# A change to a kernel

A Trainium2 kernel in Tile for eight cores. Each change is traced through the code before it is run; then its result is given, and at the end why.

## The inputs

From the reference program:

~~~python
D_MODEL = 1024
BATCH = 1
SEQ = 256
DEPTH = 1
D_MIX = D_MODEL
D_LRU = D_MIX // 2
N_LRU_BLOCKS = 8
LRU_BLOCK = D_LRU // N_LRU_BLOCKS
CONV_WIDTH = 4
RG_C = 8.0
N_HEADS = 8
HEAD_DIM = (D_MIX - D_LRU) // N_HEADS
D_ATTN = N_HEADS * HEAD_DIM
ROT_DIM = HEAD_DIM // 4
ROPE_THETA = 500000.0
MOBA_BLOCK = 256
MOBA_TOPK = 3
Q_CHUNK = 8
MEM_LEN = 256
N_XHEADS = 4
XHEAD_DIM = D_MODEL // N_XHEADS
N_GROUPS = 4
EXPERTS_PER_GROUP = 8
N_EXPERTS = N_GROUPS * EXPERTS_PER_GROUP
EXPERT_TOPK = 2
D_FF_EXPERT = D_MODEL // 2
MOE_ROWS = 128
D_IN = 2 * D_LRU + 3 * D_ATTN
EPS = 1e-6
kernel_name = 'hymba_rglru_moba_hmoe_block'
~~~

The reference program's inputs, by name, type and shape, before any split over the cores:

~~~text
x: bfloat16 [1, 256, 1024]
mem: bfloat16 [1, 256, 1024]
norm_mix: bfloat16 [1, 1024]
w_in: bfloat16 [1, 1024, 2560]
conv_w: bfloat16 [1, 4, 512]
conv_b: bfloat16 [1, 512]
w_rg: bfloat16 [1, 8, 64, 64]
b_rg: bfloat16 [1, 512]
w_ig: bfloat16 [1, 8, 64, 64]
b_ig: bfloat16 [1, 512]
lru_lambda: bfloat16 [1, 512]
norm_lru_out: bfloat16 [1, 512]
norm_attn_out: bfloat16 [1, 512]
w_out: bfloat16 [1, 1024, 1024]
norm_cross: bfloat16 [1, 1024]
norm_mem: bfloat16 [1, 1024]
w_xq: bfloat16 [1, 1024, 1024]
w_xkv: bfloat16 [1, 1024, 2048]
w_xo: bfloat16 [1, 1024, 1024]
norm_ffn: bfloat16 [1, 1024]
w_router_group: bfloat16 [1, 1024, 4]
b_router_group: bfloat16 [1, 4]
w_router_expert: bfloat16 [1, 1024, 32]
b_router_expert: bfloat16 [1, 32]
w_gate_up: bfloat16 [1, 32, 1024, 1024]
w_down: bfloat16 [1, 32, 512, 1024]
norm_final: bfloat16 [1024]
~~~

## The kernel

This version passes the check below. Parts that the changes do not touch are left out, as marked.

~~~python
import numpy as np
import concourse.bass as bass
from concourse import mybir
from concourse.masks import make_identity
BF = mybir.dt.bfloat16
F16 = mybir.dt.float16
F32 = mybir.dt.float32
AF = mybir.ActivationFunctionType
OP = mybir.AluOpType
AX = mybir.AxisListType
EPS = 1e-6
ALL = ("core_a", "core_b", "hbm")
HEAD = ("core_a", "core_b")
CAP = 32
N0, N1, N2, N3 = 17, 8, 7, 7
def input_shard_spec():
    return {
        "conv_w": (None, None, ALL),
        "conv_b": (None, ALL),
        "w_rg": (None, ALL, None, None),
        "b_rg": (None, ALL),
        "w_ig": (None, ALL, None, None),
# ... lines 23 to 36 left out
    }
def _rope_tables():
    inv = 500000.0 ** (-np.arange(0, 16, 2, dtype=np.float32) / 16)
    ang = np.arange(256, dtype=np.float32)[:, None] * inv[None, :].astype(np.float32)
    c, s = np.cos(ang).T, np.sin(ang).T
    return np.concatenate([np.concatenate([c, c], 0), np.concatenate([-s, s], 0)], 1).astype(np.float32)
def kernel(tc, ins, outs):
    nc = tc.nc
    G8 = [list(range(8))]
    act, ts, tt, stt = nc.scalar.activation, nc.vector.tensor_scalar, nc.vector.tensor_tensor, nc.vector.scalar_tensor_tensor
    def dep(inst, on):
        tc.add_manual_dep(inst.ins, on.ins.name, mybir.DependencyInfo(mybir.DependencyClass.Sync, mybir.DependencyReason.DATA), reason="pace")
    def order(inst, on):
        tc.add_manual_dep(inst.ins, on.ins.name, mybir.DependencyInfo(mybir.DependencyClass.NoSync, mybir.DependencyReason.SCHED_ONLY), reason="order")
    ENG = {mybir.EngineType.PE, mybir.EngineType.Activation, mybir.EngineType.DVE, mybir.EngineType.SP}
    with tc.manual_schedule(engines=ENG), tc.tile_pool(name="sb", bufs=1) as sb, tc.tile_pool(name="psum", bufs=6, space=bass.MemoryType.PSUM) as pp, tc.tile_pool(name="psum2", bufs=2, space=bass.MemoryType.PSUM) as pp2:
        SHARE = {'R3': 't1', 'wk': 't1', 'wv': 't2', 'R5': 't2', 'xs': 't3', 'P6': 't3', 'xh': 't4', 'R6': 't4', 'P6b': 't8', 'R6b': 't1', 'xl': 't5', 'R2': 't5', 'mT': 't6', 'R7': 't6', 'mL': 't7', 'ot': 't7', 'W': 't8', 'P2': 't8', 'rope': 't9', 's1': 't9', 'rc': 't10', 'yb': 't10', 'junk2': 't10', 'junk3': 't9', 'dgx': 't20', 'dgm': 't20', 'Wsw': 't11', 'xsel': 't11', 'xp': 't12', 'hs': 't12', 'hb': 't13', 'r1': 't13', 'hT': 't14', 'r2': 't14', 'O': 't15', 'qT': 't15', 'kT': 't16', 'h2gT': 't16', 'wo': 't17', 'R4': 't17', 'ysq': 't18', 'h1gT': 't18'}
        def T(shape, dt, name):
            return sb.tile(shape, dt, name=name, tag=SHARE.get(name, name))
        def PS(dt=F32):
            return pp.tile([128, 512 if dt == F32 else 1024], dt, tag="ps", name="ps")
        def PK(dt=F32):
            return pp2.tile([128, 512 if dt == F32 else 1024], dt, tag="pk", name="pk")
        class InOrder:
            last = None
            def __getattr__(self, name):
                def call(*a, **k):
                    i = getattr(nc.gpsimd, name)(*a, **k)
                    if InOrder.last is not None:
                        order(i, InOrder.last)
                    InOrder.last = i
                    return i
                return call
        gp = InOrder()
        epst = T([128, 1], F32, "epst")
        nc.vector.memset(epst[:], EPS)
        xs = T([128, 2, 1024], BF, "xs")
        xv = ins["x"][0].rearrange("(h p) d -> p h d", p=128)
# ... lines 75 to 78 left out
        epst2 = T([128, 1], F32, "epst2")
        act(epst2[:], epst[:], AF.Square)
        pid = nc.sync.partition_id()
        onesb = T([128, 512], BF, "onesb")
        nc.vector.memset(onesb[:], 1.0)
        pls = pld = gp.dma_start
        ptt, pts = gp.tensor_tensor, gp.tensor_scalar
        lam = T([64, 1], BF, "lam")
        pls(out=lam[:], in_=ins["lru_lambda"][0].rearrange("(c o) -> c o", o=1))
        def ident(t):
            gp.memset(t[:], 0.0)
            gp.affine_select(out=t[:], in_=t[:], compare_op=OP.not_equal, fill=1.0, base=0, pattern=[[-1, 128]], channel_multiplier=1)
        idb = T([128, 128], BF, "idb")
        ident(idb)
        id32 = T([128, 128], F32, "id32")
        ident(id32)
        nhalf = T([128, 8], F32, "nhalf")
        gp.memset(nhalf[:], -0.5)
        prow = T([8, 128], BF, "prow")
        nc.vector.memset(prow[:], 0.0)
        W = T([128, 8, 320], BF, "W")
        i_w = []
        wj = ins["w_in"][0].rearrange("(p k) (j c) -> p (k j) c", p=128, j=5)
        for k in (0, 2, 4, 6):
            i_w.append(nc.sync.dma_start(out=W[:, k:k + 2].rearrange("p k (j c) -> p (k j) c", j=5), in_=wj[:, 5 * k:5 * k + 10, bass.ds(pid * 64, 64)]))
        wrib = T([64, 128], BF, "wrib")
        pls(out=wrib[:, 0:64], in_=ins["w_rg"][0, 0])
        pls(out=wrib[:, 64:128], in_=ins["w_ig"][0, 0])
        gmm = T([128, 8], BF, "gmm")
        pls(out=prow[6:7, 64:128], in_=ins["b_ig"][0:1, :])
        pls(out=prow[7:8, 0:64], in_=ins["norm_lru_out"][0:1, :])
        pls(out=prow[7:8, 64:128], in_=ins["norm_attn_out"][0:1, :])
        rope = T([128, 512], F32, "rope")
        rt = nc.inline_tensor(_rope_tables(), name="ropetab")
        nc.vector.memset(rope[:, 0:256], 1.0)
        nc.vector.memset(rope[:, 256:512], 0.0)
        nc.sync.dma_start(out=rope[0:16, :], in_=rt[:, :])
        nc.sync.dma_start(out=rope[64:80, :], in_=rt[:, :])
        nc.sync.dma_start(out=prow[0:4, 0:64], in_=ins["conv_w"][0])
        nc.sync.dma_start(out=prow[4:5, 0:64], in_=ins["conv_b"][0:1, :])
        nc.sync.dma_start(out=prow[6:7, 0:64], in_=ins["b_rg"][0:1, :])
        prow2 = T([2, 128], BF, "prow2")
        wr = T([128, 36], BF, "wr")
# ... lines 122 to 124 left out
        mh = pid % 2
        ms = T([128, 2, 1024], BF, "ms")
        wk = T([128, 8, 256], BF, "wk")
        wv = T([128, 8, 256], BF, "wv")
# ... lines 129 to 135 left out
        wxov = ins["w_xo"][0].rearrange("(k p) c -> p k c", p=128)
        bulk = [(ms[:, 0], ins["mem"][0, bass.ds(mh * 128, 128), :]), (ms[:, 1], ins["mem"][0, bass.ds(128 - mh * 128, 128), :])]
        bulk += [(wk[:, k:k + 4], kvv[:, k:k + 4, bass.ds(hd, 256)]) for k in (0, 4)]
        bulk += [(wv[:, k:k + 4], kvv[:, k:k + 4, bass.ds(hd + 1024, 256)]) for k in (0, 4)]
# ... lines 140 to 155 left out
        bulk = iter(bulk)
        def load(n, after=None):
            for j in range(n):
                x = next(bulk, None)
                if x is None:
                    return
                d = nc.sync.dma_start(out=x[0], in_=x[1])
                if after is not None and j == 0:
                    dep(d, after)
                dep(d, prev[-4])
                prev.append(d)
        load(N0)
        ones32 = T([128, 128], F32, "ones32")
        nc.vector.memset(ones32[:], 1.0)
        Wsw = T([128, 8, 128], BF, "Wsw")
        nc.vector.memset(Wsw[:], 0.0)
        xp = T([64, 259], F32, "xp")
        nc.vector.memset(xp[:, 0:3], 0.0)
        P1f = T([128, 264], F32, "P1")
        P1 = P1f[:].bitcast(BF)
        nc.vector.memset(P1f[:, 256:264], 0.0)
        pidv = nc.vector.partition_id()
        def rsqrt(out, ss, n, cols, tmp):
            gp.tensor_scalar(tmp, ss, 1.0 / n, EPS, OP.mult, OP.add)
            gp.tensor_tensor(out, tmp, nhalf[:, 0:cols], OP.pow)
        def warm(n, src, ncol=512):
            w = PK()
            for _ in range(n):
                nc.tensor.matmul(w[:, 0:ncol], onesb[:, 0:128], src, start=True, stop=True)
        warm(5, onesb[:])
        gmix32 = T([128, 8], F32, "gmix32")
        nc.vector.tensor_copy(gmix32[:], gmr[:])
        junk = T([128, 1024], BF, "junk")
        junk2 = T([128, 1024], BF, "junk2")
        ssx = T([128, 4], F32, "ssx")
        rsx = T([128, 2], F32, "rsx")
        e1 = T([64, 12], F32, "e1")
        xh = T([128, 8, 256], BF, "xh")
        xl = T([128, 8, 256], BF, "xl")
        dgx = T([128, 2, 128], F32, "dgx")
        act(junk[:], xs[:, 0], AF.Square, accum_out=ssx[:, 0:1])
        stt(junk2[:], xs[:, 1], 1.0, xs[:, 1], OP.mult, OP.mult, accum_out=ssx[:, 1:2])
        def wswap(k):
            for b in (0, 64):
                gp.tensor_copy(Wsw[:, k, b:b + 8], W[:, k, 128 + b + 8:128 + b + 16])
                gp.tensor_copy(Wsw[:, k, b + 8:b + 16], W[:, k, 128 + b:128 + b + 8])
        rsqrt(rsx[:], ssx[:, 0:2], 1024, 2, ssx[:, 2:4])
        for h in range(2):
            pts(dgx[:, h], id32[:], rsx[:, h:h + 1], None, OP.mult)
        wswap(slice(0, 4))
        pld(out=gmm[:], in_=ins["norm_mem"][0].rearrange("(p k) -> p k", p=128))
        wswap(slice(4, 8))
        def split2(pt, k2, g32, hi, lo):
            for k in (k2, k2 + 1):
                act(hi[:, k], pt[:, 256 * (k - k2):256 * (k - k2) + 256], AF.Copy, scale=g32[:, k:k + 1])
            for k in (k2, k2 + 1):
                stt(lo[:, k], pt[:, 256 * (k - k2):256 * (k - k2) + 256], g32[:, k:k + 1], hi[:, k], OP.mult, OP.subtract)
        def tpose2(src, k2):
            pt = PS(BF)
            for k in range(2):
                for h in range(2):
                    nc.tensor.transpose(pt[:, 256 * k + 128 * h:256 * k + 128 * h + 128], src[:, h].rearrange("p (d k) -> p k d", k=8)[:, k2 + k], idb[:])
            return pt
        xpt = [PS(BF) for _ in range(4)]
        for h in range(2):
            for k in range(8):
                nc.tensor.transpose(xpt[k // 2][:, 256 * (k % 2) + 128 * h:256 * (k % 2) + 128 * h + 128], xs[:, h].rearrange("p (d k) -> p k d", k=8)[:, k], idb[:])
        for k in range(0, 8, 2):
            split2(xpt[k // 2], k, gmix32, xh, xl)
            if k == 0:
                stt(e1[:, 8:9], lam[:], -1.0, lam[:], OP.mult, OP.min)
            if k == 4:
                act(e1[:, 1:2], e1[:, 8:9], AF.Exp)
        p_lru, p_qk, p_sw, p_v = PS(), PS(), PS(), PS()
        bcx, p_pr = PK(), PK(BF)
        def proj1(dst, wt, k):
            for i, a in enumerate((xh, xl)):
                nc.tensor.matmul(dst[:, 0:256], wt, a[:, k], start=(k == 0 and i == 0), stop=(k == 7 and i == 1))
        for k in range(8):
            proj1(p_lru, W[:, k, 0:128], k)
            if k % 2:
                proj1(p_qk, W[:, k // 2, 128:256], k // 2)
            if k == 6:
                nc.tensor.matmul(bcx[:, 0:256], ones32[:], dgx[:].rearrange("p h t -> p (h t)"), start=True, stop=True)
        nc.tensor.transpose(p_pr[:, 0:8], prow[:], idb[0:8, 0:8])
        for k in range(4, 8):
            proj1(p_qk, W[:, k, 128:256], k)
        for k in range(8):
            proj1(p_sw, Wsw[:, k], k)
        rbc = T([128, 256], F32, "rbc")
        act(rbc[:], bcx[:, 0:256], AF.Copy)
        rc = T([128, 512], F32, "rc")
        r1 = T([128, 256], F32, "r1")
        r2 = T([128, 256], F32, "r2")
        ptt(rc[:, 256:512], rope[:, 256:512], rbc[:], OP.mult)
        ptt(rc[:, 0:256], rope[:, 0:256], rbc[:], OP.mult)
        prm = T([128, 8], F32, "prm")
        nc.vector.tensor_copy(prm[:], p_pr[:, 0:8])
        cw32, cb32 = prm[0:64, 0:4], prm[0:64, 4:5]
        gy = prm[:, 7:8]
        bri = T([128, 1], F32, "bri")
        pts(bri[:], prm[:, 6:7], 0.5, None, OP.mult)
        wri = T([64, 128], F32, "wri")
        gp.tensor_copy(wri[:], wrib[:])
        mask = T([128, 3, 128], F32, "mask")
        gp.memset(mask[:], 0.0)
        for j in (0, 2):
            gp.affine_select(out=mask[:, j], in_=mask[:, j], pattern=[[-1, 128]], compare_op=OP.is_ge, fill=-1e30, base=0, channel_multiplier=1)
        tt(xp[:, 3:259], p_lru[0:64, 0:256], rbc[0:64], OP.mult)
        xc = T([64, 256], F32, "xc")
        sp4 = T([64, 2], F32, "sp4")
        qT = T([64, 256], F32, "qT")
        kT = T([64, 256], F32, "kT")
        def conv(j):
            stt(xc[:], xp[:, j:j + 256], cw32[:, j:j + 1], xc[:], OP.mult, OP.add)
        ts(e1[:, 2:3], e1[:, 1:2], 2.0, None, OP.add)
        ts(xc[:], xp[:, 0:256], cw32[:, 0:1], cb32, OP.mult, OP.add)
        nc.vector.reciprocal(e1[:, 2:3], e1[:, 2:3])
        conv(1)
        tt(e1[:, 2:3], e1[:, 2:3], e1[:, 1:2], OP.mult)
        conv(2)
        tt(e1[:, 3:4], e1[:, 2:3], e1[:, 2:3], OP.mult)
        conv(3)
        ts(e1[:, 4:5], e1[:, 3:4], 2.0 / 3, 2.0, OP.mult, OP.add)
        ts(e1[:, 7:8], lam[:], -1.0, 0.0, OP.mult, OP.max)
        ts(e1[:, 3:4], e1[:, 3:4], -0.5, 0.5, OP.mult, OP.add)
        tt(e1[:, 4:5], e1[:, 4:5], e1[:, 2:3], OP.mult)
        act(e1[:, 5:6], e1[:, 4:5], AF.Tanh, scale=0.5)
        tt(r1[:], p_qk[:, 0:256], rc[:, 0:256], OP.mult)
        nc.vector.reciprocal(e1[:, 3:4], e1[:, 3:4])
        tt(e1[:, 6:7], e1[:, 2:3], e1[:, 5:6], OP.subtract)
        tt(r2[:], p_sw[:, 0:256], rc[:, 256:512], OP.mult)
        tt(e1[:, 6:7], e1[:, 6:7], e1[:, 3:4], OP.mult)
        tt(qT[:], r1[0:64], r2[0:64], OP.add)
        tt(e1[:, 4:5], e1[:, 4:5], e1[:, 6:7], OP.add)
        tt(kT[:], r1[64:128], r2[64:128], OP.add)
        tt(e1[:, 4:5], e1[:, 4:5], e1[:, 7:8], OP.add)
        g = T([64, 256], F32, "g")
        ts(sp4[:, 1:2], e1[:, 4:5], -4.0, None, OP.mult)
        ts(sp4[:, 0:1], e1[:, 4:5], 4.0, None, OP.mult)
        tt(g[:], p_lru[64:128, 0:256], rbc[64:128], OP.mult)
        ssm = T([128, 4], F32, "ssm")
        rsm = T([128, 2], F32, "rsm")
        act(junk[:], ms[:, 0], AF.Square, accum_out=ssm[:, 0:1])
        g2 = T([64, 256], F32, "g2")
        ptt(g2[:], g[:], g[:], OP.mult)
        pts(g2[:], g2[:], 0.044715, 1.0, OP.mult, OP.add)
        ptt(g2[:], g2[:], g[:], OP.mult)
        gmem32 = T([128, 8], F32, "gmem32")
        gp.tensor_copy(gmem32[:], gmm[:])
        pld(out=prow2[0:1, :], in_=ins["norm_cross"][0:1, :])
        pld(out=prow2[1:2, :], in_=ins["norm_ffn"][0:1, :])
        pld(out=wr[:, 0:4], in_=ins["w_router_group"][0])
        pld(out=wr[:, 4:36], in_=ins["w_router_expert"][0])
        pld(out=rb[:, 0:4], in_=ins["b_router_group"][0].partition_broadcast(128))
        pld(out=rb[:, 4:36], in_=ins["b_router_expert"][0].partition_broadcast(128))
        pld(out=gfrow[:], in_=ins["norm_ffn"][0].partition_broadcast(128))
        pld(out=gzrow[:], in_=ins["norm_final"][:].partition_broadcast(128))
        p_g, p_s = PS(), PS()
        nc.tensor.matmul(p_g[:, 0:256], wri[:], xc[:], start=True, stop=True)
        for h in range(2):
            for k in range(8):
                for i, a in enumerate((xh, xl)):
                    nc.tensor.matmul(p_v[:, 64 * h:64 * h + 64], a[:, k, 128 * h:128 * h + 128], W[:, k, 256:320], start=(k == 0 and i == 0), stop=(k == 7 and i == 1))
        nc.tensor.matmul(p_s[:, 0:128], qT[:, 0:128], kT[:, 0:128], start=True, stop=True)
        nc.tensor.matmul(p_s[:, 128:384], qT[:, 128:256], kT[:], start=True, stop=True)
        pk = (PK(), PK())
        mpt = [tpose2(ms, k) for k in (0, 2, 4, 6)]
        tr = T([64, 256], F32, "tr")
        ti = T([64, 256], F32, "ti")
        act(tr[:], p_g[0:64, 0:256], AF.Tanh, bias=bri[0:64], scale=0.5)
        act(ti[:], p_g[64:128, 0:256], AF.Tanh, bias=bri[64:128], scale=0.5)
        av = T([64, 256], F32, "av")
        th_ = T([64, 256], F32, "th_")
        act(av[:], tr[:], AF.Exp, bias=sp4[:, 1:2], scale=sp4[:, 1:2])
        act(th_[:], tr[:], AF.Tanh, bias=sp4[:, 0:1], scale=sp4[:, 0:1])
        sm = T([128, 384], F32, "sm")
        mx = T([128, 6], F32, "mx")
        blks = ((0, 128), (128, 384))
        stt(sm[:], p_s[:, 0:384], 0.125, mask[:].rearrange("p a b -> p (a b)"), OP.mult, OP.add)
        for i, (a, b) in enumerate(blks):
            nc.vector.reduce_max(mx[:, i:i + 1], sm[:, a:b], AX.X, negate=True)
            act(sm[:, a:b], sm[:, a:b], AF.Exp, bias=mx[:, i:i + 1], accum_out=mx[:, 2 + i:3 + i])
        act(g2[:], g2[:], AF.Tanh, scale=0.7978845608028654)
        a2 = T([64, 256], F32, "a2")
        tt(a2[:], av[:], av[:], OP.mult)
        stt(a2[:], a2[:], 1.0, th_[:], OP.add, OP.mult)
        act(a2[:], a2[:], AF.Sqrt)
        stt(ti[:], ti[:], 1.0, xc[:], OP.add, OP.mult)
        dg = T([128, 2, 128], F32, "dg")
        nc.vector.reciprocal(mx[:, 4:6], mx[:, 2:4])
        for i in range(2):
            ts(dg[:, i], id32[:], mx[:, 4 + i:5 + i], None, OP.mult)
        v32 = T([128, 2, 64], F32, "v32")
        for h in range(2):
            ts(v32[:, h], p_v[:, 64 * h:64 * h + 64], rsx[:, h:h + 1], None, OP.mult)
        p_t = PS()
        for i in range(3):
            nc.tensor.matmul(p_t[:, 128 * i:128 * i + 128], sm[:, 128 * i:128 * i + 128], dg[:, min(i, 1)], start=True, stop=True)
        pT = T([128, 3, 128], F32, "pT")
        nc.vector.tensor_copy(pT[:].rearrange("p a b -> p (a b)"), p_t[:, 0:384])
        stt(g2[:], g2[:], 1.0, g[:], OP.add, OP.mult)
        p_y = PS()
        pyv = p_y[64:128]
        nc.tensor.matmul(pyv[:, 0:128], v32[:, 0], pT[:, 0], start=True, stop=True)
        nc.tensor.matmul(pyv[:, 128:256], v32[:, 0], pT[:, 1], start=True, stop=False)
        nc.tensor.matmul(pyv[:, 128:256], v32[:, 1], pT[:, 2], start=False, stop=True)
        ysq = T([128, 256], F32, "ysq")
        R1t = T([128, 8 * 264], F32, "R1")
        R1f = R1t[:].rearrange("p (r f) -> p r f", r=8)
        R1 = R1t[:].bitcast(BF).rearrange("p (r f) -> p r f", r=8)
        p_n = p_y[:, 256:260]
        def sumsq(a):
            for j in range(4):
                nc.tensor.matmul(p_n[a:a + 64, j:j + 1], ysq[a:a + 64, 64 * j:64 * j + 64], ones32[a:a + 64, 0:1], start=True, stop=True)
        stt(ti[:], ti[:], 0.5, a2[:], OP.mult, OP.mult)
        hs = T([64, 256], F32, "hs")
        nc.vector.tensor_tensor_scan(hs[:], av[:], ti[:], 0.0, OP.mult, OP.add)
        act(P1[64:128, 0:256], pyv[:, 0:256], AF.Copy, scale=gy[64:128])
        act(ysq[64:128], pyv[:, 0:256], AF.Square)
        Y = T([64, 256], F32, "Y")
        stt(Y[:], hs[:], 0.5, g2[:], OP.mult, OP.mult)
        stt(P1[64:128, 256:512], pyv[:, 0:256], gy[64:128], P1[64:128, 0:256], OP.mult, OP.subtract)
        sumsq(64)
        act(P1f[64:128, 256:260], p_n[64:128, 0:4], AF.Copy)
        ts(P1[0:64, 0:256], Y[:], gy[0:64], None, OP.mult)
        act(ysq[0:64], Y[:], AF.Square)
        stt(P1[0:64, 256:512], Y[:], gy[0:64], P1[0:64, 0:256], OP.mult, OP.subtract)
        sumsq(0)
        i_P1 = act(P1f[0:64, 256:260], p_n[0:64, 0:4], AF.Copy)
        def exchange(dst, src, **pat):
            with tc.collective(replica_groups=G8, shared_outs=[dst[:]], sems=1) as cc:
                (r,) = cc.sems
                inc = cc.remote_dma_broadcast_einops(dst[:], src[:], remote_sem=r, **pat)
                cc.wait_inc(r, inc, acquire=[dst[:]])
        with tc.collective(replica_groups=G8, shared_outs=[R1f[:]], sems=2) as cc:
            ra, rl = cc.sems
            ia = cc.remote_dma_broadcast_einops(R1f[64:128], P1f[64:128], remote_sem=ra, repeat="R p f -> S p R f")
            il = cc.remote_dma_broadcast_einops(R1f[0:64], P1f[0:64], remote_sem=rl, repeat="R p f -> S p R f")
            cc.wait_inc(ra, ia, acquire=[R1f[64:128]])
            cc.wait_inc(rl, il, acquire=[R1f[0:64]])
        load(N1, i_P1)
        mT = T([128, 8, 256], BF, "mT")
        mL = T([128, 8, 256], BF, "mL")
        bcm = p_t
        act(junk[:], ms[:, 1], AF.Square, accum_out=ssm[:, 1:2])
        rsqrt(rsm[:], ssm[:, 0:2], 1024, 2, ssm[:, 2:4])
        dgm = T([128, 2, 128], F32, "dgm")
        for h in range(2):
            pts(dgm[:, h], id32[:], rsm[:, h:h + 1], None, OP.mult)
        kx = T([128, 2, 256], F32, "kx")
        vx = T([128, 2, 128], F16, "vx")
        for k in range(0, 8, 2):
            split2(mpt[k // 2], k, gmem32, mT, mL)
            for kk in (k, k + 1):
                for i, m in enumerate((mT, mL)):
                    for b in range(2):
                        nc.tensor.matmul(pk[b][:, 0:256], wk[:, kk, 128 * b:128 * b + 128], m[:, kk], start=(kk == 0 and i == 0), stop=(kk == 7 and i == 1))
        nc.tensor.matmul(bcm[:, 0:256], ones32[:], dgm[:].rearrange("p h t -> p (h t)"), start=True, stop=True)
        mbc = T([128, 256], F32, "mbc")
        act(mbc[:], bcm[:, 0:256], AF.Copy)
        xown = T([128, 2, 128], BF, "xown")
        nc.vector.tensor_copy(xown[:], xs[:, :, bass.ds(pidv * 128, 128)])
        prm2 = T([128, 2], F32, "prm2")
        nc.tensor.matmul(p_t[:, 256:258], prow2[:], idb[0:2, 0:2], start=True, stop=True)
        nc.vector.tensor_copy(prm2[:], p_t[:, 256:258])
        gc, gf = prm2[:, 0:1], prm2[:, 1:2]
        PV = T([128, 8, 128], F16, "PV")
        VO = T([128, 8, 128], F16, "VO")
        ssy = T([128, 8], F32, "ssy")
        rsy = T([128, 4], F32, "rsy")
        for j, a in ((1, 64), (0, 0)):
            for t in range(2):
                nc.vector.reduce_sum(ssy[64 * t:64 * t + 64, j:j + 3:2], R1f[a:a + 64, :, 256 + t:260:2].rearrange("p r f -> p f r"), AX.X)
        rsqrt(rsy[:], ssy[:, 0:4], 512, 4, ssy[:, 4:8])
        h1 = T([128, 2, 128], F32, "h1")
        ss1 = T([128, 2], F32, "ss1")
# ... lines 433 to 435 left out
        h1gT = T([128, 256], F32, "h1gT")
        pLA = [[PS(), PS()] for h in range(2)]
        for a in (64, 0):
            for h in range(2):
                for R in range(8):
                    for i in range(2):
                        c0 = 256 * i + 128 * h
                        nc.tensor.matmul(pLA[h][a // 64][:, 0:128], R1[a:a + 64, R, c0:c0 + 128], wo[a:a + 64, R, :], start=(R == 0 and i == 0), stop=(R == 7 and i == 1))
        p_h = [PS(), PS()]
        for h in range(2):
            stt(h1[:, h], pLA[h][1][:, 0:128], rsy[:, 2 * h + 1:2 * h + 2], xown[:, h], OP.mult, OP.add)
        for h in range(2):
            stt(h1[:, h], pLA[h][0][:, 0:128], rsy[:, 2 * h:2 * h + 1], h1[:, h], OP.mult, OP.add)
            nc.tensor.transpose(p_h[h][:, 0:128], h1[:, h], id32[:])
        for h in range(2):
            act(junk[:, 0:128], h1[:, h], AF.Square, accum_out=P2f[:, 0, h, 128:129])
            ts(P2[:, 0, h, 0:128], p_h[h][:, 0:128], gc, None, OP.mult)
            stt(P2[:, 0, h, 128:256], p_h[h][:, 0:128], gc, P2[:, 0, h, 0:128], OP.mult, OP.subtract)
            nc.vector.tensor_copy(P2f[:, 1, h], P2f[:, 0, h])
            nc.scalar.copy(P2f[:, 2, h], P2f[:, 0, h])
            i_P2 = gp.tensor_copy(P2f[:, 3, h], P2f[:, 0, h])
        for h in range(2):
            act(h1gT[:, 128 * h:128 * h + 128], p_h[h][:, 0:128], AF.Copy, scale=gf)
        R2t = T([128, 8 * 129], F32, "R2")
        R2f = R2t[:].rearrange("p (r f) -> p r f", r=8)
# ... lines 461 to 463 left out
        load(N2, i_P2)
        act(e1[:, 0:1], e1[:, 1:2], AF.Exp)
        for b in range(2):
            tt(kx[:, b], pk[b][:, 0:256], mbc[:], OP.mult)
        pv = PS()
        for b in range(2):
            for k in range(8):
                for i, m in enumerate((mT, mL)):
                    nc.tensor.matmul(pv[:, 128 * b:128 * b + 128], wv[:, k, 128 * b:128 * b + 128], m[:, k, 0:128], start=(k == 0 and i == 0), stop=(k == 7 and i == 1))
        tt(vx[:], pv[:, 0:256].rearrange("p (b m) -> p b m", b=2), mbc[:, 0:128].unsqueeze(1).to_broadcast([128, 2, 128]), OP.mult)
        for n in range(2):
            po = PS()
            for b in range(2):
                nc.tensor.matmul(po[:], vx[:, b], wxo[:, b, 512 * n:512 * n + 512], start=(b == 0), stop=(b == 1))
            act(PV[:, 4 * n:4 * n + 4].rearrange("p a b -> p (a b)"), po[:], AF.Copy)
        p_q = PS()
        for b in range(2):
            for R in range(8):
                for i in range(2):
                    nc.tensor.matmul(p_q[:, 128 * b:128 * b + 128], wxq[:, R, 128 * b:128 * b + 128], R2[:, R, 128 * i:128 * i + 128], start=(R == 0 and i == 0), stop=(R == 7 and i == 1))
        qx = T([128, 2, 128], F32, "qx")
        ssq = T([128, 6], F32, "ssq")
        nc.vector.reduce_sum(ssq[:, 0:1], R2f[:, :, 128:129].rearrange("p r f -> p f r"), AX.X)
        rsqrt(ssq[:, 2:3], ssq[:, 0:1], 1024, 1, ssq[:, 1:2])
        gp.tensor_scalar(ssq[:, 3:4], ssq[:, 2:3], 1.0 / 16, None, OP.mult)
        exchange(VO, PV, rearrange="R p S f -> S p R f")
        p_x = PS()
        for b in range(2):
            (act(qx[:, b], p_q[:, 128 * b:128 * b + 128], AF.Copy) if b == 0 else nc.vector.tensor_copy(qx[:, b], p_q[:, 128 * b:128 * b + 128]))
        for b in range(2):
            nc.tensor.matmul(p_x[:, 0:256], qx[:, b], kx[:, b], start=(b == 0), stop=(b == 1))
        mxx = T([128, 4], F32, "mxx")
        nc.vector.reduce_max(mxx[:, 0:1], p_x[:, 0:256], AX.X, negate=True)
        tt(mxx[:, 1:2], mxx[:, 0:1], ssq[:, 3:4], OP.mult)
        px = T([128, 256], F16, "px")
        act(px[:], p_x[:, 0:256], AF.Exp, bias=mxx[:, 1:2], scale=ssq[:, 3:4], accum_out=mxx[:, 2:3])
        nc.vector.reciprocal(mxx[:, 3:4], mxx[:, 2:3])
        dgq = T([128, 128], F16, "dgq")
        ts(dgq[:], id32[:], mxx[:, 3:4], None, OP.mult)
        p_p = PS()
        for b in range(2):
            nc.tensor.matmul(p_p[:, 128 * b:128 * b + 128], px[:, 128 * b:128 * b + 128], dgq[:], start=True, stop=True)
        P3 = T([128, 256], F16, "P3")
        i_P3 = act(P3[:], p_p[:, 0:256], AF.Copy)
        R3 = T([128, 8, 256], F16, "R3")
        exchange(R3, P3, repeat="R p f -> S p R f")
        load(N3, i_P3)
        warm(10, onesb[:])
        triu = T([128, 128], BF, "triu")
        gp.affine_select(out=triu[:], in_=onesb[:, 0:128], pattern=[[1, 128]], compare_op=OP.is_gt, fill=0.0, base=0, channel_multiplier=-1)
        iot = T([128, CAP], F32, "iot")
        gp.iota(iot[:], pattern=[[1, CAP]], base=0, channel_multiplier=0, allow_small_or_imprecise_dtypes=True)
        wr32 = T([128, 36], F32, "wr32")
        gp.tensor_copy(wr32[:], wr[:])
        p_2T, p_2N = PS(), PS()
        for tr_, p_2 in ((True, p_2T), (False, p_2N)):
            for th in range(2):
                for hd_ in range(4):
                    for j in range(2):
                        a, b = VO[:, 2 * hd_ + j, :], R3[:, 2 * hd_ + th, 128 * (j ^ th):128 * (j ^ th) + 128]
                        if not tr_:
                            a, b = b, a
                        nc.tensor.matmul(p_2[:, 128 * th:128 * th + 128], a, b, start=(hd_ == 0 and j == 0), stop=(hd_ == 3 and j == 1))
        h2gT = T([128, 256], F32, "h2gT")
        h2 = T([128, 2, 128], F32, "h2")
        h1f, h2f = h1[:].rearrange("p a b -> p (a b)"), h2[:].rearrange("p a b -> p (a b)")
        P4 = T([128, 2, 37], F32, "P4")
        stt(h2gT[:], p_2T[:, 0:256], gf, h1gT[:], OP.mult, OP.add)
        for h in range(2):
            tt(h2[:, h], p_2N[:, 128 * h:128 * h + 128], h1[:, h], OP.add)
        act(junk[:, 0:128], h2[:, 0], AF.Square, accum_out=P4[:, 0, 36:37])
        junk3 = T([128, 128], BF, "junk3")
        stt(junk3[:], h2[:, 1], 1.0, h2[:, 1], OP.mult, OP.mult, accum_out=P4[:, 1, 36:37])
        p_r = PS()
        for h in range(2):
            nc.tensor.matmul(p_r[:, 36 * h:36 * h + 36], h2gT[:, 128 * h:128 * h + 128], wr32[:], start=True, stop=True)
        warm(14, onesb[:])
        i_P4 = act(P4[:, :, 0:36], p_r[:, 0:72].rearrange("p (h e) -> p h e", h=2), AF.Copy)
        R4 = T([128, 8, 74], F32, "R4")
# ... lines 543 to 554 left out
        rs2 = T([128, 2, 2], F32, "rs2")
        gp.tensor_scalar(rs2[:, :, 0:1], lg[:, :, 36:37], 1.0 / 1024, EPS, OP.mult, OP.add)
        gp.tensor_tensor(rs2[:, :, 1:2], rs2[:, :, 0:1], nhalf[:, 0:2].unsqueeze(2), OP.pow)
        L = T([128, 2, 36], F32, "L")
        for h in range(2):
            stt(L[:, h], lg[:, h, 0:36], rs2[:, h, 1:2], rb[:], OP.mult, OP.add)
        gl, el = L[:, :, 0:4], L[:, :, 4:36].rearrange("p h (g e) -> p h g e", g=4)
        bc = lambda ap, n: ap.to_broadcast([128, 2, n])
# ... lines 563 to 572 left out
        nc.vector.reduce_max(rt_[:, :, 0], gl, AX.X)
        tt(ed[:], el, m1[:].unsqueeze(3).to_broadcast([128, 2, 4, 8]), OP.subtract)
        tt(gd[:], gl, bc(rt_[:, :, 0:1], 4), OP.subtract)
        act(ge[:], gd[:], AF.Exp)
        ts(e2[:], ed[:], 0.0, -1e30, OP.is_ge, OP.mult)
        ts(gd[:], gd[:], 0.0, None, OP.is_ge)
        tt(e2[:], e2[:], ed[:], OP.add)
        nc.vector.reduce_sum(rt_[:, :, 1], ge[:], AX.X)
        nc.vector.reduce_max(m2[:], e2[:], AX.X)
        act(w2[:], m2[:], AF.Exp)
        nc.vector.reciprocal(rt_[:, :, 2], rt_[:, :, 1])
        tt(sel[:], ed[:], m2[:].unsqueeze(3).to_broadcast([128, 2, 4, 8]), OP.is_ge)
        act(ed[:], ed[:], AF.Exp)
        ts(w2[:], w2[:], 1.0, None, OP.add)
        tt(sel[:], sel[:], gd[:].unsqueeze(3).to_broadcast([128, 2, 4, 8]), OP.mult)
        nc.vector.reciprocal(w2[:], w2[:])
        Mo = T([128, 2, 4], F32, "Mo")
        Go = T([128, 2, 4], F32, "Go")
# ... lines 591 to 611 left out
        O = T([128, 8, CAP], F32, "O")
        Og = T([128, 8, CAP], BF, "Og")
        Ow = T([128, 2, 128], BF, "Ow")
        GT = T([128, 256], BF, "GT")
# ... lines 616 to 619 left out
        yb = T([128, 1024], BF, "yb")
        def experts(first):
            tt(O[:], iot[:].unsqueeze(1).to_broadcast([128, 8, CAP]), pos[:].rearrange("p h e -> p (h e)").unsqueeze(2).to_broadcast([128, 8, CAP]), OP.is_equal)
            for h in range(2):
# ... lines 624 to 674 left out
        with tc.collective(replica_groups=G8, shared_outs=[R6[:]], sems=1) as cc:
            (r,) = cc.sems
            inc = cc.remote_dma_broadcast_einops(R6[:], P6[:], remote_sem=r, rearrange="R p S h f -> S p R h f")
            cc.wait_inc(r, inc, acquire=[R6[:]])
        def total(R, dst):
            for h in range(2):
                p_f = PS()
                for r in range(8):
                    nc.tensor.matmul(p_f[:, 0:128], idb[:], R[:, r, h], start=(r == 0), stop=(r == 7))
                tt(dst[:, h], p_f[:, 0:128], h2[:, h], OP.add)
# ... lines 685 to 718 left out
~~~

## The check

Each version is built for the chip and then run in the instruction-level simulator with its race detector on. The run must end, and the outputs must be finite and agree with the reference within bounds. A version can fail by a data race, a semaphore race, a deadlock, NaN or inf, wrong values, a read of memory that it has not written, or a refusal by the build. The simulator fills memory that was never written with NaN and refuses most reads of bytes that still belong to an earlier tile. Tile gives a tile its slot at its first write; tiles of one tag take their slots in the order in which the code first writes them, while other ready work may be reordered; a deadlock over slots is found when the kernel is built.

## Change 1, to the kernel above

~~~diff
--- before.py
+++ after.py
@@ -178,6 +178,9 @@
         def rsqrt(out, ss, n, cols, tmp):
             gp.tensor_scalar(tmp, ss, 1.0 / n, EPS, OP.mult, OP.add)
             gp.tensor_tensor(out, tmp, nhalf[:, 0:cols], OP.pow)
+        def warm2(n):
+            for _ in range(n):
+                nc.tensor.matmul(p_s[:], onesb[:, 0:128], onesb[:], start=True, stop=True)
         def warm(n, src, ncol=512):
             w = PK()
             for _ in range(n):
@@ -226,83 +229,93 @@
                 stt(e1[:, 8:9], lam[:], -1.0, lam[:], OP.mult, OP.min)
             if k == 4:
                 act(e1[:, 1:2], e1[:, 8:9], AF.Exp)
-        p_lru, p_qk, p_sw, p_v = PS(), PS(), PS(), PS()
+        p_lru, p_qk, p_sw, p_v, p_g = PS(), PS(), PS(), PS(), PS()
         bcx, p_pr = PK(), PK(BF)
-        def proj1(dst, wt, k):
-            for i, a in enumerate((xh, xl)):
-                nc.tensor.matmul(dst[:, 0:256], wt, a[:, k], start=(k == 0 and i == 0), stop=(k == 7 and i == 1))
+        xhl = (xh, xl)
+        def proj(dst, wt, k, i, first, last):
+            nc.tensor.matmul(dst[:, 0:256], wt, xhl[i][:, k], start=first, stop=last)
         for k in range(8):
-            proj1(p_lru, W[:, k, 0:128], k)
-            if k % 2:
-                proj1(p_qk, W[:, k // 2, 128:256], k // 2)
             if k == 6:
                 nc.tensor.matmul(bcx[:, 0:256], ones32[:], dgx[:].rearrange("p h t -> p (h t)"), start=True, stop=True)
-        nc.tensor.transpose(p_pr[:, 0:8], prow[:], idb[0:8, 0:8])
-        for k in range(4, 8):
-            proj1(p_qk, W[:, k, 128:256], k)
+                nc.tensor.transpose(p_pr[:, 0:8], prow[:], idb[0:8, 0:8])
+            for i in range(2):
+                proj(p_lru, W[:, k, 0:128], k, i, k == 0 and i == 0, k == 7 and i == 1)
+            proj(p_qk, W[:, k, 128:256], k, 0, k == 0, False)
         for k in range(8):
-            proj1(p_sw, Wsw[:, k], k)
+            proj(p_qk, W[:, k, 128:256], k, 1, False, k == 7)
+        wri = T([64, 128], F32, "wri")
+        xc = T([64, 256], F32, "xc")
+        for k in range(6):
+            for i in range(2):
+                proj(p_sw, Wsw[:, k], k, i, k == 0 and i == 0, False)
         rbc = T([128, 256], F32, "rbc")
         act(rbc[:], bcx[:, 0:256], AF.Copy)
         rc = T([128, 512], F32, "rc")
         r1 = T([128, 256], F32, "r1")
         r2 = T([128, 256], F32, "r2")
+        gp.tensor_copy(wri[:], wrib[:])
+        ptt(rc[:, 0:256], rope[:, 0:256], rbc[:], OP.mult)
         ptt(rc[:, 256:512], rope[:, 256:512], rbc[:], OP.mult)
-        ptt(rc[:, 0:256], rope[:, 0:256], rbc[:], OP.mult)
+        sp4 = T([64, 2], F32, "sp4")
+        qT = T([64, 256], F32, "qT")
+        kT = T([64, 256], F32, "kT")
+        ts(e1[:, 2:3], e1[:, 1:2], 2.0, None, OP.add)
+        ts(e1[:, 7:8], lam[:], -1.0, 0.0, OP.mult, OP.max)
+        nc.vector.reciprocal(e1[:, 2:3], e1[:, 2:3])
+        tt(e1[:, 2:3], e1[:, 2:3], e1[:, 1:2], OP.mult)
+        tt(e1[:, 3:4], e1[:, 2:3], e1[:, 2:3], OP.mult)
+        ts(e1[:, 4:5], e1[:, 3:4], 2.0 / 3, 2.0, OP.mult, OP.add)
+        ts(e1[:, 3:4], e1[:, 3:4], -0.5, 0.5, OP.mult, OP.add)
+        tt(e1[:, 4:5], e1[:, 4:5], e1[:, 2:3], OP.mult)
+        act(e1[:, 5:6], e1[:, 4:5], AF.Tanh, scale=0.5)
         prm = T([128, 8], F32, "prm")
         nc.vector.tensor_copy(prm[:], p_pr[:, 0:8])
         cw32, cb32 = prm[0:64, 0:4], prm[0:64, 4:5]
         gy = prm[:, 7:8]
+        tt(xp[:, 3:259], p_lru[0:64, 0:256], rbc[0:64], OP.mult)
         bri = T([128, 1], F32, "bri")
         pts(bri[:], prm[:, 6:7], 0.5, None, OP.mult)
-        wri = T([64, 128], F32, "wri")
-        gp.tensor_copy(wri[:], wrib[:])
+        def conv(j):
+            stt(xc[:], xp[:, j:j + 256], cw32[:, j:j + 1], xc[:], OP.mult, OP.add)
+        nc.vector.reciprocal(e1[:, 3:4], e1[:, 3:4])
+        ts(xc[:], xp[:, 0:256], cw32[:, 0:1], cb32, OP.mult, OP.add)
+        tt(e1[:, 6:7], e1[:, 2:3], e1[:, 5:6], OP.subtract)
+        conv(1)
+        tt(e1[:, 6:7], e1[:, 6:7], e1[:, 3:4], OP.mult)
+        conv(2)
+        tt(e1[:, 4:5], e1[:, 4:5], e1[:, 6:7], OP.add)
+        conv(3)
+        nc.tensor.matmul(p_g[:, 0:256], wri[:], xc[:], start=True, stop=True)
+        for k in range(6, 8):
+            for i in range(2):
+                proj(p_sw, Wsw[:, k], k, i, False, k == 7 and i == 1)
+        tt(e1[:, 4:5], e1[:, 4:5], e1[:, 7:8], OP.add)
+        g = T([64, 256], F32, "g")
+        tt(g[:], p_lru[64:128, 0:256], rbc[64:128], OP.mult)
+        ts(sp4[:, 1:2], e1[:, 4:5], -4.0, None, OP.mult)
+        ts(sp4[:, 0:1], e1[:, 4:5], 4.0, None, OP.mult)
+        tt(r1[:], p_qk[:, 0:256], rc[:, 0:256], OP.mult)
+        tt(r2[:], p_sw[:, 0:256], rc[:, 256:512], OP.mult)
+        tt(qT[:], r1[0:64], r2[0:64], OP.add)
+        tt(kT[:], r1[64:128], r2[64:128], OP.add)
+        ssm = T([128, 4], F32, "ssm")
+        rsm = T([128, 2], F32, "rsm")
+        for h in range(2):
+            act(junk[:], ms[:, h], AF.Square, accum_out=ssm[:, h:h + 1])
+        g2 = T([64, 256], F32, "g2")
+        ptt(g2[:], g[:], g[:], OP.mult)
+        pts(g2[:], g2[:], 0.044715, 1.0, OP.mult, OP.add)
+        ptt(g2[:], g2[:], g[:], OP.mult)
         mask = T([128, 3, 128], F32, "mask")
         gp.memset(mask[:], 0.0)
         for j in (0, 2):
             gp.affine_select(out=mask[:, j], in_=mask[:, j], pattern=[[-1, 128]], compare_op=OP.is_ge, fill=-1e30, base=0, channel_multiplier=1)
-        tt(xp[:, 3:259], p_lru[0:64, 0:256], rbc[0:64], OP.mult)
-        xc = T([64, 256], F32, "xc")
-        sp4 = T([64, 2], F32, "sp4")
-        qT = T([64, 256], F32, "qT")
-        kT = T([64, 256], F32, "kT")
-        def conv(j):
-            stt(xc[:], xp[:, j:j + 256], cw32[:, j:j + 1], xc[:], OP.mult, OP.add)
-        ts(e1[:, 2:3], e1[:, 1:2], 2.0, None, OP.add)
-        ts(xc[:], xp[:, 0:256], cw32[:, 0:1], cb32, OP.mult, OP.add)
-        nc.vector.reciprocal(e1[:, 2:3], e1[:, 2:3])
-        conv(1)
-        tt(e1[:, 2:3], e1[:, 2:3], e1[:, 1:2], OP.mult)
-        conv(2)
-        tt(e1[:, 3:4], e1[:, 2:3], e1[:, 2:3], OP.mult)
-        conv(3)
-        ts(e1[:, 4:5], e1[:, 3:4], 2.0 / 3, 2.0, OP.mult, OP.add)
-        ts(e1[:, 7:8], lam[:], -1.0, 0.0, OP.mult, OP.max)
-        ts(e1[:, 3:4], e1[:, 3:4], -0.5, 0.5, OP.mult, OP.add)
-        tt(e1[:, 4:5], e1[:, 4:5], e1[:, 2:3], OP.mult)
-        act(e1[:, 5:6], e1[:, 4:5], AF.Tanh, scale=0.5)
-        tt(r1[:], p_qk[:, 0:256], rc[:, 0:256], OP.mult)
-        nc.vector.reciprocal(e1[:, 3:4], e1[:, 3:4])
-        tt(e1[:, 6:7], e1[:, 2:3], e1[:, 5:6], OP.subtract)
-        tt(r2[:], p_sw[:, 0:256], rc[:, 256:512], OP.mult)
-        tt(e1[:, 6:7], e1[:, 6:7], e1[:, 3:4], OP.mult)
-        tt(qT[:], r1[0:64], r2[0:64], OP.add)
-        tt(e1[:, 4:5], e1[:, 4:5], e1[:, 6:7], OP.add)
-        tt(kT[:], r1[64:128], r2[64:128], OP.add)
-        tt(e1[:, 4:5], e1[:, 4:5], e1[:, 7:8], OP.add)
-        g = T([64, 256], F32, "g")
-        ts(sp4[:, 1:2], e1[:, 4:5], -4.0, None, OP.mult)
-        ts(sp4[:, 0:1], e1[:, 4:5], 4.0, None, OP.mult)
-        tt(g[:], p_lru[64:128, 0:256], rbc[64:128], OP.mult)
-        ssm = T([128, 4], F32, "ssm")
-        rsm = T([128, 2], F32, "rsm")
-        act(junk[:], ms[:, 0], AF.Square, accum_out=ssm[:, 0:1])
-        g2 = T([64, 256], F32, "g2")
-        ptt(g2[:], g[:], g[:], OP.mult)
-        pts(g2[:], g2[:], 0.044715, 1.0, OP.mult, OP.add)
-        ptt(g2[:], g2[:], g[:], OP.mult)
         gmem32 = T([128, 8], F32, "gmem32")
         gp.tensor_copy(gmem32[:], gmm[:])
+        rsqrt(rsm[:], ssm[:, 0:2], 1024, 2, ssm[:, 2:4])
+        dgm = T([128, 2, 128], F32, "dgm")
+        for h in range(2):
+            pts(dgm[:, h], id32[:], rsm[:, h:h + 1], None, OP.mult)
         pld(out=prow2[0:1, :], in_=ins["norm_cross"][0:1, :])
         pld(out=prow2[1:2, :], in_=ins["norm_ffn"][0:1, :])
         pld(out=wr[:, 0:4], in_=ins["w_router_group"][0])
@@ -311,14 +324,13 @@
         pld(out=rb[:, 4:36], in_=ins["b_router_expert"][0].partition_broadcast(128))
         pld(out=gfrow[:], in_=ins["norm_ffn"][0].partition_broadcast(128))
         pld(out=gzrow[:], in_=ins["norm_final"][:].partition_broadcast(128))
-        p_g, p_s = PS(), PS()
-        nc.tensor.matmul(p_g[:, 0:256], wri[:], xc[:], start=True, stop=True)
+        p_s = PS()
+        nc.tensor.matmul(p_s[:, 0:128], qT[:, 0:128], kT[:, 0:128], start=True, stop=True)
+        nc.tensor.matmul(p_s[:, 128:384], qT[:, 128:256], kT[:], start=True, stop=True)
         for h in range(2):
             for k in range(8):
                 for i, a in enumerate((xh, xl)):
                     nc.tensor.matmul(p_v[:, 64 * h:64 * h + 64], a[:, k, 128 * h:128 * h + 128], W[:, k, 256:320], start=(k == 0 and i == 0), stop=(k == 7 and i == 1))
-        nc.tensor.matmul(p_s[:, 0:128], qT[:, 0:128], kT[:, 0:128], start=True, stop=True)
-        nc.tensor.matmul(p_s[:, 128:384], qT[:, 128:256], kT[:], start=True, stop=True)
         pk = (PK(), PK())
         mpt = [tpose2(ms, k) for k in (0, 2, 4, 6)]
         tr = T([64, 256], F32, "tr")
@@ -329,32 +341,37 @@
         th_ = T([64, 256], F32, "th_")
         act(av[:], tr[:], AF.Exp, bias=sp4[:, 1:2], scale=sp4[:, 1:2])
         act(th_[:], tr[:], AF.Tanh, bias=sp4[:, 0:1], scale=sp4[:, 0:1])
+        act(g2[:], g2[:], AF.Tanh, scale=0.7978845608028654)
+        act(e1[:, 9:10], epst[0:64], AF.Ln)
         sm = T([128, 384], F32, "sm")
         mx = T([128, 6], F32, "mx")
+        dg = T([128, 2, 128], F32, "dg")
+        a2 = T([64, 256], F32, "a2")
+        v32 = T([128, 2, 64], F32, "v32")
         blks = ((0, 128), (128, 384))
         stt(sm[:], p_s[:, 0:384], 0.125, mask[:].rearrange("p a b -> p (a b)"), OP.mult, OP.add)
         for i, (a, b) in enumerate(blks):
             nc.vector.reduce_max(mx[:, i:i + 1], sm[:, a:b], AX.X, negate=True)
             act(sm[:, a:b], sm[:, a:b], AF.Exp, bias=mx[:, i:i + 1], accum_out=mx[:, 2 + i:3 + i])
-        act(g2[:], g2[:], AF.Tanh, scale=0.7978845608028654)
-        a2 = T([64, 256], F32, "a2")
         tt(a2[:], av[:], av[:], OP.mult)
         stt(a2[:], a2[:], 1.0, th_[:], OP.add, OP.mult)
-        act(a2[:], a2[:], AF.Sqrt)
+        act(a2[:], a2[:], AF.Ln)
+        act(a2[:], a2[:], AF.Exp, scale=0.5)
+        for i in range(2):
+            nc.vector.reciprocal(mx[:, 4 + i:5 + i], mx[:, 2 + i:3 + i])
+            ts(dg[:, i], id32[:], mx[:, 4 + i:5 + i], None, OP.mult)
         stt(ti[:], ti[:], 1.0, xc[:], OP.add, OP.mult)
-        dg = T([128, 2, 128], F32, "dg")
-        nc.vector.reciprocal(mx[:, 4:6], mx[:, 2:4])
-        for i in range(2):
-            ts(dg[:, i], id32[:], mx[:, 4 + i:5 + i], None, OP.mult)
-        v32 = T([128, 2, 64], F32, "v32")
         for h in range(2):
             ts(v32[:, h], p_v[:, 64 * h:64 * h + 64], rsx[:, h:h + 1], None, OP.mult)
+        stt(g2[:], g2[:], 1.0, g[:], OP.add, OP.mult)
         p_t = PS()
         for i in range(3):
             nc.tensor.matmul(p_t[:, 128 * i:128 * i + 128], sm[:, 128 * i:128 * i + 128], dg[:, min(i, 1)], start=True, stop=True)
         pT = T([128, 3, 128], F32, "pT")
+        hs = T([64, 256], F32, "hs")
+        stt(ti[:], ti[:], 0.5, a2[:], OP.mult, OP.mult)
         nc.vector.tensor_copy(pT[:].rearrange("p a b -> p (a b)"), p_t[:, 0:384])
-        stt(g2[:], g2[:], 1.0, g[:], OP.add, OP.mult)
+        nc.vector.tensor_tensor_scan(hs[:], av[:], ti[:], 0.0, OP.mult, OP.add)
         p_y = PS()
         pyv = p_y[64:128]
         nc.tensor.matmul(pyv[:, 0:128], v32[:, 0], pT[:, 0], start=True, stop=True)
@@ -368,9 +385,6 @@
         def sumsq(a):
             for j in range(4):
                 nc.tensor.matmul(p_n[a:a + 64, j:j + 1], ysq[a:a + 64, 64 * j:64 * j + 64], ones32[a:a + 64, 0:1], start=True, stop=True)
-        stt(ti[:], ti[:], 0.5, a2[:], OP.mult, OP.mult)
-        hs = T([64, 256], F32, "hs")
-        nc.vector.tensor_tensor_scan(hs[:], av[:], ti[:], 0.0, OP.mult, OP.add)
         act(P1[64:128, 0:256], pyv[:, 0:256], AF.Copy, scale=gy[64:128])
         act(ysq[64:128], pyv[:, 0:256], AF.Square)
         Y = T([64, 256], F32, "Y")
@@ -398,11 +412,6 @@
         mT = T([128, 8, 256], BF, "mT")
         mL = T([128, 8, 256], BF, "mL")
         bcm = p_t
-        act(junk[:], ms[:, 1], AF.Square, accum_out=ssm[:, 1:2])
-        rsqrt(rsm[:], ssm[:, 0:2], 1024, 2, ssm[:, 2:4])
-        dgm = T([128, 2, 128], F32, "dgm")
-        for h in range(2):
-            pts(dgm[:, h], id32[:], rsm[:, h:h + 1], None, OP.mult)
         kx = T([128, 2, 256], F32, "kx")
         vx = T([128, 2, 128], F16, "vx")
         for k in range(0, 8, 2):
~~~

### Trace

1. Hunks in diff order.
- `warm2`: new function writing `p_s[:]`. No printed line calls it.
- Projections: `p_g` joins the `PS()` tuple. `proj1` becomes `proj(dst, wt, k, i, first, last)`. `bcx` and `p_pr` move to the top of trip k=6. `p_sw` is split into k 0..5 and 6..7.
- Vector block: the `e1` chain, conv, `g`, r1/r2 and qT/kT are reordered. `wri` is copied earlier. The `p_g` matmul follows conv(3). `mask` falls behind `g2`. `ssm`, `rsm` and `dgm` (tag t20) move up.
- `p_s` matmuls go before `p_v`.
- Softmax block: `g2` Tanh moves up, an Ln goes into `e1[:, 9:10]`, Sqrt becomes Ln then Exp with scale 0.5, the reciprocals are split, and `hs` (tag t12) moves up.
- Two removals: the old `hs` lines and the old `ssm`/`dgm` lines.

2. `warm2` names `p_s`, a local of `kernel` bound later. With no call it emits nothing. Lines left out are the same in both versions, and the earlier one had no such name, so no hidden call exists.

3. Accumulation flags. `p_lru`: k=0,i=0 gives first=True; k=3 gives False/False; k=7,i=1 gives last=True. `p_qk`: trip k=0 with i=0 is first, the i=0 pass runs to k=7 with last False, then the second loop uses i=1 with first False, and k=7 is last. That is 16 terms, each (k, i) once. `p_sw`: k=0,i=0 is first; k 1..5 are neither; after the `p_g` matmul, k=6 is False/False and k=7,i=1 is last. Do the interleaved groups clear each other's bits? The Trainium skill's PSUM page limits a `first_mm` clear to one bank on the quadrants written. `p_lru`, `p_qk`, `p_sw`, `p_g` and `bcx` are separate tiles, each one 2 KiB bank, so the open `p_sw` group survives `p_g`'s start.

4. Slots of tag `ps`, six banks, by first write: xpt0..3 take four, `p_lru` the fifth, `p_qk` the sixth. Then `p_sw` is 7th, `p_g` 8th, `p_s` 9th, `p_v` 10th, mpt0..3 11th to 14th, `p_t` 15th and `p_y` 16th. Could PE stall for ever?
- 7th to 10th need the xpt releases. Their readers are the `split2` act/stt lines, all ahead of the `e1` chain on both engines.
- mpt0..2 need `p_lru`, `p_qk` and `p_sw`, last read by `g`, `r1` and `r2`. Those vector lines wait for matmuls that PE has already issued ahead of mpt.
- mpt3 needs another bank: `p_g`, read by `tr` and `ti`, or `p_s`, read by the `sm` stt. `tr` needs `bri` and the `p_g` matmul, both earlier.
- `p_t` and `p_y` need the remaining two banks. `p_s` goes at `sm`; `p_v` goes at `ts(v32...)`, ahead of the `pT` copy that needs `p_t`.
No ring of waits appears.

5. Tag `pk`, two banks: `w`, `bcx`, `p_pr`, then the two `pk`. `p_pr` follows the `warm` matmuls, which have no readers. The `pk` pair waits for `act(rbc...)` and the `prm` copy, neither of which waits for `pk`. `bcx` at k=6 needs `dgx`, made by Pool from `rsx`. Its sums come from `ssx` before `split2`, so PE's earlier stop there is only a delay.

6. Does the split of `p_sw` close a cycle? PE waits at `p_g` for `xc`. The vector queue reaches conv(3) through `prm`, `p_lru`, `rbc`, and `e1[:, 5:6]` from ScalarE's Tanh. That Tanh follows `rbc` on its queue and needs only `e1[:, 4:5]`, written before. `r2`, which needs the end of `p_sw`, comes after conv(3). The wait runs one way.

7. The `e1` chain by column: c2 = 1/(2+c1)·c1; c3 = c2²; c4 = c3·2/3+2; c3 = 0.5−0.5·c3; c4 *= c2; c5 = tanh(c4/2); c3 = 1/c3; c6 = (c2−c5)·c3; c4 += c6; c4 += c7. The old order gives the same values at every read. c7 is written before its use. Tanh reads c4 before the later additions, and Tile's access history covers that crossing of engines.

8. Pool order: wri, rc low, rc high, bri, three `g2` steps, mask, gmem32, `rsqrt(rsm)`, dgm, DMAs. `g2` needs `g`, which precedes `r1` and depends on `rbc`, not on rc. `mask` is read by the `sm` stt; Pool reaches it without needing `sm`. `rsqrt(rsm)` needs both `ssm` columns, now written by `act(junk[:], ms[:, h], ...)` ahead of `tr`. Both halves of `ms` are the first two `bulk` entries, and `load(N0)` issues 17. `prev` is partly left out, but those loads were already needed by `tpose2(ms, ...)` ahead of `i_P1`. The DMAs behind `dgm` feed later reads only.

9. Shared tags. t20: `dgm` takes over from `dgx`, whose last reader is the `bcx` matmul. t12: `hs` takes over from `xp`, whose last reader is conv(3), well before the scan. t10: `rc` follows `junk2`; its first write is now the low half, and both halves are written before `r1` and `r2` read them. t15 and t16 begin with qT and kT as before. No first write waits on something behind itself.

10. Which write does each new read meet? `epst[0:64]` was memset over 128 partitions. `e1` has 12 columns, so column 9 is in range, and the result of ln(1e-6) is finite and unread by the printed lines. `wri` and `xc` are made before the matmul that uses them. `mx[:, 2+i]` is written by the Exp's `accum_out` before each single reciprocal. Columns 4 and 5 both get filled, so `dg[:, 0]` and `dg[:, 1]` hold the same numbers.

11. Could Ln meet zero or less? `sp4` holds ±4·s with s = softplus(−lam). With z = 4s(1+tr) ≥ 0, `av` = exp(−z) and `th_` = tanh(z), so `a2` = (1+exp(−2z))·tanh(z) = 1−exp(−2z). For ordinary lam this is positive: s = 0.01 and tr = 0 give z = 0.04 and `a2` ≈ 0.077. Ln gives −2.57, half of it exponentiated gives 0.277, which is the root. A zero needs tr to round to −1 or s to vanish; even then exp(−inf) is 0 by the Trainium skill's ScalarE page, though an inf on the way would be flagged. The draw of lam is not printed, so a small doubt stays. Rounding added is near the error Exp already has in `av`; a router flip from it is unlikely.

12. Tail order: `ti` = (ti+1)·xc precedes `ti`·0.5·a2, which follows the Exp on ScalarE; then the scan reads `av` and `ti`. `g2` is tanh'd on ScalarE before the vector stt, and `Y` reads `hs` and `g2` afterwards. The scan sits behind the `pT` copy, and PE's `p_y` needs only `pT` and `v32`. Partition starts for the moved two-input operations agree: 0 with 0 and 64 with 64. No GpSimd operand is PSUM. The removed blocks carried no explicit wait.

13. Weighing: no certain fault was met. Remaining doubts are the numerics of Ln/Exp and unseen lines. The riskiest new access is `act(a2[:], a2[:], AF.Ln)`, closed by `stt(a2[:], a2[:], 1.0, th_[:], OP.add, OP.mult)`, which makes its input positive for ordinary lam. The forecast is a pass.

Verdict before the run: it passes the check (chance of passing: 85 in 100).

### Result

The version passed the check.

## Why change 1 passed

A near version read memory that it had not written, or went out of bounds:

~~~text
concourse.bass_interp.WorkerFailure: Worker process crashed during simulation: 1 (exit code 1), 2 (exit code 1), 3 (exit code 1), 4 (exit code 1), 5 (exit code 1), 6 (exit code 1), 7 (exit code 1), 8 (exit code 1)
Worker 1 raised RuntimeError: Attempt to read data for sbuf tensor wri_310 (id: 52) accessed memory that's uninitialized
(The other workers' errors are in this exception's `raised`, and on stderr.)
~~~

From that version to this one:

~~~diff
--- before.py
+++ after.py
@@ -246,9 +246,7 @@
         wri = T([64, 128], F32, "wri")
         xc = T([64, 256], F32, "xc")
-        for k in range(8):
-            if k == 6:
-                nc.tensor.matmul(p_g[:, 0:256], wri[:], xc[:], start=True, stop=True)
+        for k in range(6):
             for i in range(2):
-                proj(p_sw, Wsw[:, k], k, i, k == 0 and i == 0, k == 7 and i == 1)
+                proj(p_sw, Wsw[:, k], k, i, k == 0 and i == 0, False)
         rbc = T([128, 256], F32, "rbc")
         act(rbc[:], bcx[:, 0:256], AF.Copy)
@@ -288,4 +286,8 @@
         tt(e1[:, 4:5], e1[:, 4:5], e1[:, 6:7], OP.add)
         conv(3)
+        nc.tensor.matmul(p_g[:, 0:256], wri[:], xc[:], start=True, stop=True)
+        for k in range(6, 8):
+            for i in range(2):
+                proj(p_sw, Wsw[:, k], k, i, False, k == 7 and i == 1)
         tt(e1[:, 4:5], e1[:, 4:5], e1[:, 7:8], OP.add)
         g = T([64, 256], F32, "g")
~~~

The change could most easily have broken at the early `p_g` product. `nc.tensor.matmul(p_g[:, 0:256], wri[:], xc[:], start=True, stop=True)` now interrupts the open `p_sw` group, and it reads two tiles that are filled only shortly before. What keeps it right is its place after `conv(3)`. By then the code has issued `gp.tensor_copy(wri[:], wrib[:])` and all four conv writes of `xc`, so the matmul has earlier writers to wait for.

The near version put the matmul inside the `p_sw` loop under `if k == 6:`. That stands above `act(rbc[:], bcx[:, 0:256], AF.Copy)`, and so above the copy into `wri` and every write of `xc`. Its message names `wri_310` as uninitialized. `xc` had no earlier writer either, but the run stopped at `wri`.

The rule comes from the code's order and the message: a read depends only on writes issued before it, and making a tile with `T(...)` writes nothing.

Splitting the group is safe. Trips 6 and 7 pass `False` for start, and `p_g` is a different tile and bank from `p_sw`. The Trainium skill's PSUM page confines a `first_mm` clear to one bank on the quadrants written.

The trace in hindsight. The forecast was right. Step 10 decided it, with "`wri` and `xc` are made before the matmul that uses them"; steps 3 and 6 supplied the bank and queue arguments. Recounted: 16 `p_qk` terms, 12 + 4 `p_sw` terms, 16 first writes over six `ps` banks, and 1−exp(−0.08) ≈ 0.077 with root 0.277. Step 13 ranked the Ln, and not the early `p_g` product, as the riskiest new access. Step 8 rested on partly unseen `bulk` and `prev` lines, and step 11 on an unprinted draw of `lam`. The pass settles both for these inputs in the simulator: the loads arrive, and Ln followed by Exp gives values within bounds. Other values of `lam` are not run, and neither is the chip.

To carry over. When a matmul is hoisted to run earlier in the tensor queue, check in code order that every operand's writer, on whatever engine, stands above the matmul's new place; creating the tile there is not a write.
